# A change to a kernel

A Trainium2 kernel in Tile. Each change is traced through the code before it is run; then its result is given, and at the end why.

## The inputs

From the reference program:

~~~python
D_MODEL = 1024
BATCH = 1
SEQ = 2048
DEPTH = 1
CHUNK = 64
N_MIXERS = 3
PLE_DIM = 256
D_FF = 4 * D_MODEL
NORM_EPS = 1e-6
SSM_GROUP = 16
SSM_GROUPS = D_MODEL // SSM_GROUP
SSM_STATE = 64
DT_MIN = 1e-3
DT_MAX = 1e-1
CONV_WIDTH = 3
FOX_HEAD_DIM = 64
FOX_HEADS = D_MODEL // FOX_HEAD_DIM
Q_BLOCK = 128
N_SSM_LAYERS = len(range(0, DEPTH, N_MIXERS))
N_CONV_LAYERS = len(range(1, DEPTH, N_MIXERS))
N_FOX_LAYERS = len(range(2, DEPTH, N_MIXERS))
kernel_name = "interleaved_s5_shortconv_fox_trunk"
_drawn_inputs = setup_inputs
def setup_inputs(seed: int = 0) -> dict:
    key = jax.random.key(seed)
    ks = jax.random.split(key, 26)
    f32 = jnp.float32
    nrm = lambda k, shape, s: jax.random.normal(k, shape, f32) * s
    gain = lambda k, shape: 1.0 + 0.05 * jax.random.normal(k, shape, f32)
    ns, nc, nf = N_SSM_LAYERS, N_CONV_LAYERS, N_FOX_LAYERS
    G, P, H = SSM_GROUPS, SSM_STATE, SSM_GROUP
    lam_im_init = jnp.broadcast_to(jnp.arange(P, dtype=f32) * math.pi, (ns, G, P))
    return {
        "x": nrm(ks[0], (BATCH, SEQ, D_MODEL), 1.0),
        "p": nrm(ks[1], (DEPTH, BATCH, SEQ, PLE_DIM), 1.0),
        "norm_mix": gain(ks[2], (DEPTH, D_MODEL)),
        "norm_ffn": gain(ks[3], (DEPTH, D_MODEL)),
        "norm_ple": gain(ks[4], (DEPTH, D_MODEL)),
        "norm_final": gain(ks[5], (D_MODEL,)),
        "ssm_lam_re": -0.5 + 0.01 * jax.random.normal(ks[6], (ns, G, P), f32),
        "ssm_lam_im": lam_im_init + 0.01 * jax.random.normal(ks[7], (ns, G, P), f32),
        "ssm_log_dt": jax.random.uniform(ks[8], (ns, G), f32, math.log(DT_MIN), math.log(DT_MAX)),
        "ssm_b_re": nrm(ks[9], (ns, G, P, H), (2 * H) ** -0.5),
        "ssm_b_im": nrm(ks[10], (ns, G, P, H), (2 * H) ** -0.5),
        "ssm_c_re": nrm(ks[11], (ns, G, H, P), (2 * P) ** -0.5),
        "ssm_c_im": nrm(ks[12], (ns, G, H, P), (2 * P) ** -0.5),
        "ssm_d": nrm(ks[13], (ns, D_MODEL), 1.0),
        "ssm_w_glu": nrm(ks[14], (ns, D_MODEL, 2 * D_MODEL), D_MODEL ** -0.5),
        "conv_w_in": nrm(ks[15], (nc, D_MODEL, 3 * D_MODEL), D_MODEL ** -0.5),
        "conv_w": nrm(ks[16], (nc, CONV_WIDTH, D_MODEL), CONV_WIDTH ** -0.5),
        "conv_w_out": nrm(ks[17], (nc, D_MODEL, D_MODEL), D_MODEL ** -0.5),
        "fox_w_in": nrm(ks[18], (nf, D_MODEL, 3 * D_MODEL + FOX_HEADS), D_MODEL ** -0.5),
        "fox_b_f": 3.0 + 0.5 * jax.random.normal(ks[19], (nf, FOX_HEADS), f32),
        "fox_w_out": nrm(ks[20], (nf, D_MODEL, D_MODEL), D_MODEL ** -0.5),
        "mlp_w1": nrm(ks[21], (DEPTH, D_MODEL, D_FF), D_MODEL ** -0.5),
        "mlp_w2": nrm(ks[22], (DEPTH, D_FF, D_MODEL), D_FF ** -0.5),
        "ple_w": nrm(ks[23], (DEPTH, PLE_DIM, D_MODEL), PLE_DIM ** -0.5),
        "ple_gate_w": nrm(ks[24], (DEPTH, D_MODEL, D_MODEL), D_MODEL ** -0.5),
    }
def setup_inputs(seed=0):
    import zlib
    import numpy as np
    out = dict(_drawn_inputs(seed))
    spreads = {}
    factors = {'norm_mix': 2.73,
     'norm_ple': 26.102,
     'ssm_lam_re': 64.0,
     'ssm_log_dt': 2.669,
     'ssm_b_re': 10.042,
     'ssm_b_im': 9.838,
     'ssm_c_re': 3.74,
     'ssm_c_im': 10.011}
    for name, (base, spread) in spreads.items():
        noise = np.random.default_rng([zlib.crc32(name.encode()), seed]).standard_normal(out[name].shape)
        drawn = base * np.exp(spread * noise) if base else spread * noise
        out[name] = __import__('jax').numpy.asarray(drawn.astype(out[name].dtype))
    for name, factor in factors.items():
        out[name] = (out[name] * factor).astype(out[name].dtype)
    return out
~~~

## The kernel

This version passes the check below.

~~~python
import math
from contextlib import ExitStack
import concourse.bass as bass
import concourse.tile as tile
from concourse import mybir
from concourse.masks import make_identity
from concourse._compat import with_exitstack
F32 = mybir.dt.float32
F32R = mybir.dt.float32r
I32 = mybir.dt.int32
AF = mybir.ActivationFunctionType
ALU = mybir.AluOpType
PSUM = bass.MemoryType.PSUM
DRAM = bass.MemoryType.DRAM
P = 128
L = 2048
D = 1024
G = 64
H = 16
S = 64
T = 8
C = 128
HALF = T * C
KT = D // P
DFF = 4 * D
PLE = 256
EPS = 1e-6
NOCT = 8
MAGIC = 12582912.0
MANUAL = {mybir.EngineType.PE, mybir.EngineType.DVE, mybir.EngineType.Activation}
@with_exitstack
def trunk(
    ctx: ExitStack,
    tc: tile.TileContext,
    x: bass.AP,
    p: bass.AP,
    norm_mix: bass.AP,
    norm_ffn: bass.AP,
    norm_ple: bass.AP,
    norm_final: bass.AP,
    lam_re: bass.AP,
    lam_im: bass.AP,
    log_dt: bass.AP,
    b_re: bass.AP,
    b_im: bass.AP,
    c_re: bass.AP,
    c_im: bass.AP,
    d_skip: bass.AP,
    w_glu: bass.AP,
    w1: bass.AP,
    w2: bass.AP,
    ple_w: bass.AP,
    gate_w: bass.AP,
    out: bass.AP,
    dbg=None,
):
    nc = tc.nc
    pe, dve, act, pool, sp = nc.tensor, nc.vector, nc.scalar, nc.gpsimd, nc.sync
    def dump(name, ap):
        if dbg and name in dbg:
            sp.dma_start(out=dbg[name], in_=ap)
    xv = x[0].rearrange("(b c t) d -> b c t d", b=2, t=T)
    ov = out[0].rearrange("(b c t) d -> b c t d", b=2, t=T)
    pv = p[0, 0].rearrange("(b c t) d -> b c t d", b=2, t=T)
    def tt(o, a, b, op):
        return dve.tensor_tensor(out=o, in0=a, in1=b, op=op)
    def mul(o, a, b):
        return tt(o, a, b, ALU.mult)
    def add(o, a, b):
        return tt(o, a, b, ALU.add)
    def sub(o, a, b):
        return tt(o, a, b, ALU.subtract)
    def ts(o, a, s1, op0, s2=None, op1=None):
        if s2 is None:
            return dve.tensor_scalar(out=o, in0=a, scalar1=s1, scalar2=None, op0=op0)
        return dve.tensor_scalar(out=o, in0=a, scalar1=s1, scalar2=s2, op0=op0, op1=op1)
    def stt(o, a, s, b, op0, op1):
        return dve.scalar_tensor_tensor(out=o, in0=a, scalar=s, in1=b, op0=op0, op1=op1)
    def f32(ap):
        return ap.bitcast(F32)
    const = ctx.enter_context(tc.tile_pool(name="const", bufs=1))
    small = ctx.enter_context(tc.tile_pool(name="small", bufs=2))
    actp = ctx.enter_context(tc.tile_pool(name="actp", bufs=32))
    ps_tp = ctx.enter_context(tc.tile_pool(name="ps_tp", bufs=2, space=PSUM))
    ps_s5 = ctx.enter_context(tc.tile_pool(name="ps_s5", bufs=2, space=PSUM))
    ps_mm = ctx.enter_context(tc.tile_pool(name="ps_mm", bufs=4, space=PSUM))
    dram = ctx.enter_context(tc.tile_pool(name="dram", bufs=1, space=DRAM))
    w_d = dram.tile([NOCT, P, 8 * P], F32, name="w_d")
    v_d = dram.tile([NOCT, P, 8 * P], F32, name="v_d")
    k_d = dram.tile([G, H, 15 * H], F32, name="k_d")
    y_d = dram.tile([KT, 2, P, 512], F32, name="y_d")
    pp_d = dram.tile([2, T, P, D], F32, name="pp_d")
    ident = const.tile([P, P], F32, name="ident")
    make_identity(nc, ident)
    al = const.tile([P, 8, NOCT, 2, 2, 4], F32, name="al")
    carry = const.tile([P, 2, 32], F32, name="carry")
    dve.memset(carry, 0.0)
    g_ffn = const.tile([P, KT], F32, name="g_ffn")
    g_ple = const.tile([P, KT], F32, name="g_ple")
    def rstd_of(ss, n, name):
        v = small.tile([P, T], F32, tag="rs_v", name=f"v_{name}")[:, :n]
        ts(v, ss, 1.0 / D, ALU.mult, EPS, ALU.add)
        h = small.tile([P, T], I32, tag="rs_h", name=f"h_{name}")[:, :n]
        ts(h, v.bitcast(I32), 1, ALU.logical_shift_right)
        hf = small.tile([P, T], F32, tag="rs_f", name=f"hf_{name}")[:, :n]
        dve.tensor_copy(out=hf, in_=h)
        yi = small.tile([P, T], I32, tag="rs_i", name=f"yi_{name}")[:, :n]
        ts(yi, hf, -1.0, ALU.mult, 1597463007.0, ALU.add)
        y = yi.bitcast(F32)
        for k in range(3):
            q = small.tile([P, T], F32, tag="rs_q", name=f"q{k}_{name}")[:, :n]
            mul(q, y, y)
            stt(q, q, -0.5, v, ALU.mult, ALU.mult)
            y2 = small.tile([P, T], F32, tag=f"rs_y{k}", name=f"y{k}_{name}", bufs=4 if k == 2 else 2)[:, :n]
            stt(y2, q, 1.5, y, ALU.add, ALU.mult)
            y = y2
        return y
    def stat_loads(hb):
        tiles = []
        for t in range(T):
            for k in range(2):
                tl = actp.tile([P, 512], F32, tag="act", name=f"xld_{hb}_{t}_{k}")
                sp.dma_start(out=tl, in_=xv[hb, :, t, k * 512:(k + 1) * 512])
                tiles.append((t, k, tl))
        return tiles
    def stat_squares(hb, tiles):
        ss = small.tile([P, 2, T], F32, tag="ss", name=f"ss_{hb}")
        for t, k, tl in tiles:
            act.activation(tl, tl, AF.Square, accum_out=ss[:, k, t:t + 1])
        return ss
    def stat_rstd(hb, ss):
        s1 = small.tile([P, T], F32, tag="s1", name=f"s1_{hb}")
        add(s1, ss[:, 0], ss[:, 1])
        return rstd_of(s1[:, :], T, f"x{hb}")
    s5 = ExitStack()
    par = s5.enter_context(tc.tile_pool(name="par", bufs=1, side="right"))
    tmp = ExitStack()
    pr0 = tmp.enter_context(tc.tile_pool(name="pr0", bufs=1, side="right"))
    lamn = pr0.tile([G, 2, 2, S], F32, name="lamn")
    for d in range(2):
        sp.dma_start(out=lamn[:, 0, d], in_=lam_re[0])
        sp.dma_start(out=lamn[:, 1, d], in_=lam_im[0])
    ldt = pr0.tile([P, G], F32, name="ldt")
    sp.dma_start(out=ldt, in_=log_dt[0].partition_broadcast(P))
    bn = [pr0.tile([G, 2 * S, H], F32, name=f"bn{i}") for i in range(2)]
    cn = [pr0.tile([G, H, 2 * S], F32, name=f"cn{i}") for i in range(2)]
    for i, b in enumerate((b_re, b_im)):
        sp.dma_start(out=bn[i][:, 0:S], in_=b[0])
        pool.tensor_copy(out=bn[i][:, S:], in_=bn[i][:, 0:S])
    xs0 = stat_loads(0)
    for i, c in enumerate((c_re, c_im)):
        sp.dma_start(out=cn[i][:, :, 0:S], in_=c[0])
        pool.tensor_copy(out=cn[i][:, :, S:], in_=cn[i][:, :, 0:S])
    gmix = pr0.tile([P, D], F32, name="gmix")
    sp.dma_start(out=gmix, in_=norm_mix[0].partition_broadcast(P))
    dn = pr0.tile([H, 2, 4, 32], F32, name="dn")
    pool.memset(dn, 0.0)
    sp.dma_start(out=dn[:, 0, :, 0:H], in_=d_skip[0].rearrange("(j q h) -> j q h", q=4, h=H))
    sp.dma_start(out=dn[:, 1, :, 0:H], in_=norm_mix[0].rearrange("(j q h) -> j q h", q=4, h=H))
    gn = pr0.tile([KT, 2, P], F32, name="gn")
    sp.dma_start(out=gn[:, 0], in_=norm_ffn[0].rearrange("(k q) -> k q", q=P))
    sp.dma_start(out=gn[:, 1], in_=norm_ple[0].rearrange("(k q) -> k q", q=P))
    zpad = pr0.tile([P, KT, 7 * H], F32, name="zpad")
    pool.memset(zpad, 0.0)
    sp.dma_start(
        out=k_d[:].rearrange("(a b) h r -> (b h) a r", b=8)[:, :, 0:7 * H], in_=zpad)
    def ptile(name, shape=(P, G), dt=F32):
        return pr0.tile(list(shape), dt, name=name)
    tpl = ps_tp.tile([P, 2, G], F32, tag="tp", name="tp_lam")
    for i in range(2):
        pe.transpose(out=tpl[:, i], in_=lamn[:, i].rearrange("g d s -> g (d s)"),
                     identity=ident[0:G, 0:G])
    lam = ptile("lam", (P, 2, G))
    act.copy(lam, tpl)
    lr, li = lam[:, 0], lam[:, 1]
    tps = ps_tp.tile([P, 64], F32, tag="tp", name="tp_small")
    pe.transpose(out=tps[:, 0:16], in_=dn[:, 0].rearrange("j q h -> j (q h)"), identity=ident[0:H, 0:H])
    pe.transpose(out=tps[:, 16:32], in_=dn[:, 1].rearrange("j q h -> j (q h)"), identity=ident[0:H, 0:H])
    pe.transpose(out=tps[:, 32:40], in_=gn[:, 0], identity=ident[0:KT, 0:KT])
    pe.transpose(out=tps[:, 40:48], in_=gn[:, 1], identity=ident[0:KT, 0:KT])
    act.copy(g_ffn, tps[:, 32:40])
    act.copy(g_ple, tps[:, 40:48])
    dm = ptile("dm", (P, 2, H))
    act.copy(dm, tps[:, 0:32].rearrange("p (a b) -> p a b", a=2))
    dl = ptile("dl", (P, H))
    mul(dl, dm[:, 0], dm[:, 1])
    mask16 = ptile("mask16", (P, H))
    add(mask16, ident[:, 0:16], ident[:, 32:48])
    add(mask16, mask16, ident[:, 64:80])
    add(mask16, mask16, ident[:, 96:112])
    dg = par.tile([P, H, H], F32, name="dg")
    mul(dg, dl[:].unsqueeze(2).broadcast_to([P, H, H]), mask16[:].unsqueeze(1).broadcast_to([P, H, H]))
    LOG2E = 1.4426950408889634
    LN2_HI = 0.693145751953125
    LN2_LO = 1.4286067653301404e-06
    def exp_of(o, a, name):
        xc = ptile(f"xc_{name}")
        ts(xc, a, -87.0, ALU.max, 88.5, ALU.min)
        t = ptile(f"t_{name}")
        ts(t, xc, LOG2E, ALU.mult, MAGIC + 127.0, ALU.add)
        n = ptile(f"n_{name}")
        ts(n, t, MAGIC + 127.0, ALU.subtract)
        r = ptile(f"r_{name}")
        stt(r, n, -LN2_HI, xc, ALU.mult, ALU.add)
        stt(r, n, -LN2_LO, r, ALU.mult, ALU.add)
        q = ptile(f"q_{name}")
        ts(q, r, 1.0 / 5040, ALU.mult)
        for k in range(6, 0, -1):
            stt(q, q, 1.0 / math.factorial(k), r, ALU.add, ALU.mult)
        e = ptile(f"e_{name}", dt=I32)
        ts(e, t[:].bitcast(I32), 0x1FF, ALU.bitwise_and, 23, ALU.logical_shift_left)
        stt(o, q, 1.0, e[:].bitcast(F32), ALU.add, ALU.mult)
    dt = ptile("dt")
    exp_of(dt, ldt, "dt")
    th = ptile("th")
    mul(th, li, dt)
    la = ptile("la")
    mul(la, lr, dt)
    mag = ptile("mag")
    exp_of(mag, la, "mag")
    t_sc = ptile("t_sc")
    ts(t_sc, th, 2.0 / math.pi, ALU.mult, MAGIC, ALU.add)
    n_sc = ptile("n_sc")
    ts(n_sc, t_sc, MAGIC, ALU.subtract)
    r_sc = ptile("r_sc")
    stt(r_sc, n_sc, -1.5703125, th, ALU.mult, ALU.add)
    stt(r_sc, n_sc, -4.837512969970703e-4, r_sc, ALU.mult, ALU.add)
    stt(r_sc, n_sc, -7.549789948768648e-8, r_sc, ALU.mult, ALU.add)
    z_sc = ptile("z_sc")
    mul(z_sc, r_sc, r_sc)
    sn = ptile("sn")
    ts(sn, z_sc, -1.9515295891e-4, ALU.mult, 8.3321608736e-3, ALU.add)
    mul(sn, sn, z_sc)
    stt(sn, sn, -1.6666654611e-1, z_sc, ALU.add, ALU.mult)
    mul(sn, sn, r_sc)
    add(sn, sn, r_sc)
    cs = ptile("cs")
    ts(cs, z_sc, 2.443315711809948e-5, ALU.mult, -1.388731625493765e-3, ALU.add)
    mul(cs, cs, z_sc)
    stt(cs, cs, 4.166664568298827e-2, z_sc, ALU.add, ALU.mult)
    stt(cs, cs, -0.5, z_sc, ALU.add, ALU.mult)
    ts(cs, cs, 1.0, ALU.add)
    qi = ptile("qi", dt=I32)
    fo = ptile("fo")
    go = ptile("go")
    ts(qi, t_sc[:].bitcast(I32), 1, ALU.bitwise_and)
    dve.tensor_copy(out=fo, in_=qi)
    ts(go, fo, -1.0, ALU.mult, 1.0, ALU.add)
    t_c1 = ptile("t_c1")
    ts(t_c1, t_sc, 1.0, ALU.add)
    sg = []
    for i, src in enumerate((t_sc, t_c1)):
        si = ptile(f"si{i}", dt=I32)
        ts(si, src[:].bitcast(I32), 2, ALU.bitwise_and)
        sf = ptile(f"sf{i}")
        dve.tensor_copy(out=sf, in_=si)
        sm = ptile(f"sm{i}")
        ts(sm, sf, -1.0, ALU.mult, 1.0, ALU.add)
        sgm = ptile(f"sgm{i}")
        mul(sgm, sm, mag)
        sg.append(sgm)
    pw_r = par.tile([P, 9, G], F32, name="pw_r")
    pw_i = par.tile([P, 9, G], F32, name="pw_i")
    pool.memset(pw_r[:, 0], 1.0)
    pool.memset(pw_i[:, 0], 0.0)
    a_r, a_i = pw_r[:, 1], pw_i[:, 1]
    u1, u2, u3, u4 = ptile("u1"), ptile("u2"), ptile("u3"), ptile("u4")
    mul(u1, sn, go)
    mul(u2, cs, fo)
    mul(u3, cs, go)
    mul(u4, sn, fo)
    add(u1, u1, u2)
    add(u3, u3, u4)
    mul(a_i, u1, sg[0])
    mul(a_r, u3, sg[1])
    nr = ptile("nr")
    ts(nr, a_r, -1.0, ALU.add)
    dn1, dn2, rden = ptile("dn1"), ptile("dn2"), ptile("rden")
    mul(dn1, lr, lr)
    mul(dn2, li, li)
    add(dn1, dn1, dn2)
    dve.reciprocal(out=rden, in_=dn1)
    m1, m2, m3, m4 = ptile("m1"), ptile("m2"), ptile("m3"), ptile("m4")
    mul(m1, nr, lr)
    mul(m2, a_i, li)
    mul(m3, a_i, lr)
    mul(m4, nr, li)
    add(m1, m1, m2)
    sub(m3, m3, m4)
    c1, c2 = ptile("c1"), ptile("c2")
    mul(c1[0:S], m1[0:S], rden[0:S])
    mul(c1[S:P], m3[S:P], rden[S:P])
    stt(c2[0:S], m3[0:S], -1.0, rden[0:S], ALU.mult, ALU.mult)
    mul(c2[S:P], m1[S:P], rden[S:P])
    z1 = par.tile([P, G + 1, H], F32, name="z1")
    z2 = par.tile([P, G, H], F32, name="z2")
    y1 = par.tile([P, G, H], F32, name="y1")
    y2 = par.tile([P, G, H], F32, name="y2")
    zt = pr0.tile([P, G, H], F32, name="zt")
    zm = z1[:, 0:G]
    pool.memset(z1[:, G], 0.0)
    def dup_t(src_of, i, hh):
        ps = ps_mm.tile([P, 8, G], F32, tag="mm", name=f"bc_{i}_{hh}")
        for h in range(8):
            pe.transpose(out=ps[:, h], in_=src_of(hh * 8 + h), identity=ident[0:G, 0:G])
        return ps[:].rearrange("p h g -> p g h")
    for i, (cc, dst) in enumerate(((c1, zm), (c2, zt))):
        for hh in range(2):
            ps = dup_t(lambda h: bn[i][:, :, h], i, hh)
            hs = slice(hh * 8, hh * 8 + 8)
            mul(dst[:, :, hs], cc[:].unsqueeze(2).broadcast_to([P, G, 8]), ps)
    add(zm, zm, zt)
    mul(zm, zm, gmix[:].rearrange("p (g h) -> p g h", h=H))
    act.activation(z2[0:S], z1[S:P, 0:G], AF.Copy, scale=-1.0)
    act.activation(z2[S:P], z1[0:S, 0:G], AF.Copy)
    for hh in range(2):
        hs = slice(hh * 8, hh * 8 + 8)
        ps = dup_t(lambda h: cn[0][:, h, :], 2, hh)
        act.activation(y1[0:S, :, hs], ps[0:S], AF.Copy)
        act.activation(y2[S:P, :, hs], ps[S:P], AF.Copy, scale=-1.0)
        ps = dup_t(lambda h: cn[1][:, h, :], 3, hh)
        act.activation(y1[S:P, :, hs], ps[S:P], AF.Copy, scale=-1.0)
        act.activation(y2[0:S, :, hs], ps[0:S], AF.Copy, scale=-1.0)
    for lo, n in ((1, 1), (2, 2), (4, 4)):
        q1 = pr0.tile([P, 4, G], F32, tag="q1", name=f"q1_{lo}", bufs=2)[:, :n]
        q2 = pr0.tile([P, 4, G], F32, tag="q2", name=f"q2_{lo}", bufs=2)[:, :n]
        q3 = pr0.tile([P, 4, G], F32, tag="q3", name=f"q3_{lo}", bufs=2)[:, :n]
        q4 = pr0.tile([P, 4, G], F32, tag="q4", name=f"q4_{lo}", bufs=2)[:, :n]
        ar, ai = pw_r[:, 1:n + 1], pw_i[:, 1:n + 1]
        br = pw_r[:, lo:lo + 1].broadcast_to([P, n, G])
        bi = pw_i[:, lo:lo + 1].broadcast_to([P, n, G])
        mul(q1, ar, br)
        mul(q2, ai, bi)
        mul(q3, ar, bi)
        mul(q4, ai, br)
        sub(pw_r[:, lo + 1:lo + 1 + n], q1, q2)
        add(pw_i[:, lo + 1:lo + 1 + n], q3, q4)
    def pair(k, kind, r):
        return al[:, k, :, kind, r]
    sq = [small.tile([P, NOCT, 4], F32, name=f"sq{i}", bufs=1) for i in range(2)]
    for e in range(2):
        ls = slice(e * S, e * S + S)
        pr = pw_r[ls, 8].rearrange("p (o i e) -> p e o i", e=2, i=4)[:, e]
        pi = pw_i[ls, 8].rearrange("p (o i e) -> p e o i", e=2, i=4)[:, e]
        pool.tensor_copy(out=pair(0, 0, 0)[ls], in_=pr)
        pool.tensor_copy(out=pair(0, 1, 0)[ls], in_=pi)
    for k in range(8):
        r, i_ = pair(k, 0, 0), pair(k, 1, 0)
        pool.tensor_copy(out=pair(k, 0, 1), in_=r)
        pool.tensor_scalar(out=pair(k, 1, 1), in0=i_, scalar1=-1.0, scalar2=None, op0=ALU.mult)
        if k < 7:
            pool.tensor_tensor(out=sq[0], in0=r, in1=r, op=ALU.mult)
            pool.tensor_tensor(out=sq[1], in0=i_, in1=i_, op=ALU.mult)
            pool.tensor_tensor(out=pair(k + 1, 0, 0), in0=sq[0], in1=sq[1], op=ALU.subtract)
            pool.tensor_tensor(out=sq[0], in0=r, in1=i_, op=ALU.mult)
            pool.tensor_scalar(out=pair(k + 1, 1, 0), in0=sq[0], scalar1=2.0, scalar2=None, op0=ALU.mult)
    tmp.close()
    class Octet:
        def __init__(self, o, hb, sb, nb, rstd, sink):
            self.o, self.hb, self.sb, self.nb, self.rstd, self.sink = o, hb, sb, nb, rstd, sink
            self.g0, self.nm = 8 * o, f"{hb}_{o}"
        def tile(self, name, shape, tag=None):
            tag = tag or name
            return self.sb.tile(list(shape), F32, tag=tag, name=f"{name}_{self.nm}", bufs=self.nb.get(tag, 1))
        def norm(self):
            o = self.o
            xl = self.tile("xl", (P, T, P))
            sp.dma_start(out=xl, in_=xv[self.hb, :, :, o * P:(o + 1) * P])
            self.xn = self.tile("xn", (P, 8, T, H))
            for t in range(T):
                act.activation(self.xn[:, :, t], xl[:, t].rearrange("p (g h) -> p g h", h=H), AF.Copy,
                               scale=self.rstd[:, t:t + 1])
            if self.hb:
                self.wm = self.tile("wm", (P, 8, P))
                sp.dma_start(out=self.wm[:].rearrange("p g m -> p (g m)"), in_=w_d[o])
        def turn(self):
            self.u = self.tile("u", (P, 8, C))
            for k in range(2):
                ps = ps_tp.tile([P, 4, C], F32, tag="tp", name=f"tpu_{self.nm}_{k}")
                for j in range(4):
                    pe.transpose(out=ps[:, j], in_=self.xn[:, 4 * k + j].rearrange("p t h -> p (t h)"),
                                 identity=ident)
                act.copy(self.u[:, 4 * k:4 * k + 4], ps)
        def powers(self, pw, sl):
            return pw[:, sl, self.g0:self.g0 + 8].rearrange("p k g -> p g k").unsqueeze(3).broadcast_to([P, 8, 8, H])
        def spread(self, z):
            return z[:, self.g0:self.g0 + 8].unsqueeze(2).broadcast_to([P, 8, 8, H])
        def make_w(self):
            rv = slice(7, None, -1)
            gm = self.tile("gm", (P, 8, 8, H))
            ga = self.tile("ga", (P, 8, 8, H))
            mul(gm, self.powers(pw_r, rv), self.spread(z1))
            mul(ga, self.powers(pw_i, rv), self.spread(z2))
            add(gm, gm, ga)
            self.gm = gm
        def turn_w(self):
            gm = self.gm
            self.wm = self.tile("wm", (P, 8, P))
            for k in range(2):
                ps = ps_tp.tile([P, 4, P], F32, tag="tp", name=f"tpw_{self.nm}_{k}")
                for j in range(4):
                    pe.transpose(out=ps[:, j], in_=gm[:, 4 * k + j].rearrange("p s h -> p (s h)"),
                                 identity=ident)
                act.copy(self.wm[:, 4 * k:4 * k + 4], ps)
            sp.dma_start(out=w_d[self.o], in_=self.wm[:].rearrange("p g m -> p (g m)"))
        def make_v(self):
            o, g0 = self.o, self.g0
            self.vm = vm = self.tile("vm", (P, 8, 8, H))
            if self.hb:
                sp.dma_start(out=vm[:].rearrange("p g k h -> p (g k h)"), in_=v_d[o])
            else:
                va = self.tile("va", (P, 8, 8, H), tag="ga")
                mul(vm, self.powers(pw_r, slice(1, 9)), self.spread(y1))
                mul(va, self.powers(pw_i, slice(1, 9)), self.spread(y2))
                add(vm, vm, va)
                sp.dma_start(out=v_d[o], in_=vm[:].rearrange("p g k h -> p (g k h)"))
        def make_k(self):
            o, g0 = self.o, self.g0
            if self.hb == 0:
                vm = self.vm
                kp = ps_mm.tile([P, 2, P], F32, tag="mm", name=f"kp_{self.nm}")
                for j in range(2):
                    for q in range(4):
                        g = g0 + 4 * j + q
                        lhs = z1[:, g:g + 2].rearrange("p g h -> p (g h)")
                        qs = slice(32 * q, 32 * q + 32)
                        pe.matmul(out=kp[qs, j, 0:H], lhsT=lhs, rhs=y1[:, g], start=True, stop=True,
                                  tile_position=(0, 32 * q))
                        pe.matmul(out=kp[qs, j, H:P], lhsT=lhs,
                                  rhs=vm[:, 4 * j + q, 0:7].rearrange("p k h -> p (k h)"), start=True, stop=True,
                                  tile_position=(0, 32 * q))
                kt = self.tile("kt", (P, 2, P))
                act.copy(kt, kp)
                add(kt[:, :, 0:H], kt[:, :, 0:H], dg[:, 2 * o:2 * o + 2])
                for q in range(4):
                    sp.dma_start(
                        out=k_d[g0:g0 + 8].rearrange("(j q) h r -> q h j r", q=4)[q, :, :, 7 * H:],
                        in_=kt[32 * q:32 * q + H])
            self.mm = self.tile("mm", (P, 8, P))
            for s in range(T):
                sp.dma_start(
                    out=self.mm[s * H:(s + 1) * H],
                    in_=k_d[g0:g0 + 8].rearrange("g h r -> h g r")[:, :, (7 - s) * H:(7 - s) * H + P])
        def sums(self):
            self.xs = self.tile("xs", (P, 2, 4, C))
            sr = [ps_s5.tile([P, 4, C], F32, tag="s5", name=f"s{c}_{self.nm}") for c in range(2)]
            for c in range(2):
                for i in range(4):
                    for e in range(2):
                        pe.matmul(out=sr[c][e * S:(e + 1) * S, i], lhsT=self.wm[:, 2 * i + e, c * S:(c + 1) * S],
                                  rhs=self.u[:, 2 * i + e], start=True, stop=True)
                act.copy(self.xs[:, c], sr[c])
        def scan(self):
            xs, o, i0 = self.xs, self.o, 4 * self.o
            self.es = es = self.tile("es", (P, 2, 4, C))
            tm = self.tile("tm", (P, 16 * (C // 2)))
            def amul(k, src, n):
                t_ = tm[:, :16 * n].rearrange("p (a n) -> p a n", n=n)
                a_ = al[:, k, o].rearrange("p a r i -> p (a r i)").unsqueeze(2).broadcast_to([P, 16, n])
                s_ = src.rearrange("p r i c -> p (r i) c").unsqueeze(1).broadcast_to([P, 2, 8, n])
                mul(t_, a_, s_)
                t4 = tm[:, :16 * n].rearrange("p (a r i n) -> p a r i n", a=2, r=2, i=4)
                return t4[:, 0], t4[:, 1, ::-1]
            for k in range(6 if self.hb else 7):
                l = 1 << k
                t1, t2 = amul(k, xs[:, :, :, l - 1::2 * l], C // (2 * l))
                yield
                dst = xs[:, :, :, 2 * l - 1::2 * l]
                add(dst, dst, t1)
                yield
                add(dst, dst, t2)
                yield
            e0 = es[:, :, :, 0:1]
            cr = carry[:, :, i0:i0 + 4].unsqueeze(3)
            pool.tensor_copy(out=e0, in_=cr)
            if self.hb == 0:
                pool.tensor_copy(out=cr, in_=xs[:, :, :, C - 1:C])
            for k in range(6, -1, -1):
                l = 1 << k
                t1, t2 = amul(k, es[:, :, :, 0::2 * l], C // (2 * l))
                yield
                dst = es[:, :, :, l::2 * l]
                add(dst, t1, xs[:, :, :, l - 1::2 * l])
                yield
                add(dst, dst, t2)
                yield
        def stack(self):
            xs, es = self.xs, self.es
            dd = xs[:].rearrange("p r i c -> p (r i c)").rearrange("p (i e c) -> p i e c", i=4, e=2)
            for e in range(2):
                for c in range(2):
                    act.copy(dd[c * S:(c + 1) * S, :, e], es[e * S:(e + 1) * S, c])
            self.dd = dd.rearrange("p i e c -> p (i e) c")
        def outs(self):
            self.ym = self.tile("ym", (P, T, P), tag="xn" if self.hb else "ym")
            for k in range(2):
                ps = ps_mm.tile([P, 4, T, H], F32, tag="mm", name=f"y_{self.nm}_{k}")
                for j in range(4):
                    gl = 4 * k + j
                    o_ = ps[:, j].rearrange("p t h -> p (t h)")
                    pe.matmul(out=o_, lhsT=self.dd[:, gl], rhs=self.vm[:, gl].rearrange("p k h -> p (k h)"),
                              start=True, stop=False)
                    pe.matmul(out=o_, lhsT=self.u[:, gl], rhs=self.mm[:, gl], start=False, stop=True)
                act.activation(self.ym[:, :, 64 * k:64 * k + 64].rearrange("p t (g h) -> p g t h", h=H), ps,
                               AF.Gelu_apprx_tanh)
        def back(self):
            for k in range(2):
                ps = ps_tp.tile([P, 4, C], F32, tag="tp", name=f"tpy_{self.nm}_{k}")
                for j in range(4):
                    pe.transpose(out=ps[:, j], in_=self.ym[:, 4 * k + j], identity=ident)
                self.sink(self.o, k, ps[:].rearrange("p t c -> p (t c)"))
    def together(gens):
        gens = list(gens)
        while gens:
            gens = [g for g in gens if next(g, StopIteration) is not StopIteration]
    ah, al_ = {}, {}
    def new_act(kt, th, nm):
        ah[kt, th] = actp.tile([P, 512], F32R, tag="act", name=f"ah_{nm}_{kt}_{th}")
        al_[kt, th] = actp.tile([P, 512], F32R, tag="act", name=f"al_{nm}_{kt}_{th}")
        return ah[kt, th], al_[kt, th]
    def split(h_, l_, src):
        act.copy(h_, src)
        sub(l_, src, f32(h_))
    def sink0(kt, th, ps):
        h_, l_ = new_act(kt, th, "y0")
        split(h_[:], l_[:], ps)
    class Ple:
        wh, wl = {}, {}
        def __init__(self, hb, th):
            self.hb, self.th, self.nm = hb, th, f"{hb}_{th}"
        @classmethod
        def weights(cls):
            for k in range(2):
                for dh in range(2):
                    raw = actp.tile([P, 512], F32, tag="act", name=f"plw_{k}_{dh}")
                    sp.dma_start(out=raw, in_=ple_w[0, k * P:(k + 1) * P, dh * 512:(dh + 1) * 512])
                    cls.wh[k, dh] = actp.tile([P, 512], F32R, tag="act", name=f"plwh_{k}_{dh}")
                    cls.wl[k, dh] = actp.tile([P, 512], F32R, tag="act", name=f"plwl_{k}_{dh}")
                    split(cls.wh[k, dh][:], cls.wl[k, dh][:], raw)
        def load(self):
            self.pl = [actp.tile([P, 2, PLE], F32, tag="act", name=f"pl_{self.nm}_{j}") for j in range(2)]
            for j in range(2):
                sp.dma_start(out=self.pl[j], in_=pv[self.hb, :, 4 * self.th + 2 * j:4 * self.th + 2 * j + 2])
        def turn(self):
            self.h, self.lo = [], []
            for k in range(2):
                ps = ps_mm.tile([P, 4, C], F32, tag="mm", name=f"tpp_{self.nm}_{k}")
                for t in range(4):
                    pe.transpose(out=ps[:, t], in_=self.pl[t // 2][:, t % 2, k * P:(k + 1) * P], identity=ident)
                h_ = actp.tile([P, 512], F32R, tag="act", name=f"ph_{self.nm}_{k}")
                f_ = actp.tile([P, 512], F32, tag="act", name=f"pf_{self.nm}_{k}")
                pf = ps[:].rearrange("p t c -> p (t c)")
                act.copy(h_, pf)
                act.copy(f_, pf)
                self.h.append(h_)
                self.lo.append(f_)
        def rest(self):
            for k in range(2):
                l_ = actp.tile([P, 512], F32R, tag="act", name=f"plo_{self.nm}_{k}")
                sub(l_, self.lo[k], f32(self.h[k][:]))
                self.lo[k] = l_
        def product(self):
            wh, wl = self.wh, self.wl
            for t in range(4):
                cs_ = slice(t * C, t * C + C)
                for dh in range(2):
                    ps = ps_mm.tile([P, 512], F32, tag="mm", name=f"pp_{self.nm}_{t}_{dh}")
                    for k in range(2):
                        pe.matmul(out=ps, lhsT=self.h[k][:, cs_], rhs=wh[k, dh], start=k == 0, stop=False)
                        pe.matmul(out=ps, lhsT=self.h[k][:, cs_], rhs=wl[k, dh], start=False, stop=False)
                        pe.matmul(out=ps, lhsT=self.lo[k][:, cs_], rhs=wh[k, dh], start=False, stop=k == 1)
                    o_ = sp0.tile([P, 512], F32, tag="po", name=f"po_{self.nm}_{t}_{dh}", bufs=2)
                    act.copy(o_, ps)
                    sp.dma_start(out=pp_d[self.hb, 4 * self.th + t, :, dh * 512:(dh + 1) * 512], in_=o_)
    sp0 = s5.enter_context(tc.tile_pool(name="s5p", bufs=1, side="right"))
    nb0 = dict(u=4, vm=4, mm=3, xs=4, es=2, tm=2, xl=2)
    NP = NOCT // 2
    ples = [Ple(j // 2, j % 2) for j in range(4)]
    with tc.manual_schedule(engines=MANUAL):
        rs0 = stat_rstd(0, stat_squares(0, xs0))
        octs = [Octet(o, 0, sp0, nb0, rs0, sink0) for o in range(NOCT)]
        pairs = [octs[2 * k:2 * k + 2] for k in range(NP)]
        def each(k, *names):
            if 0 <= k < NP:
                for name in names:
                    for q in pairs[k]:
                        getattr(q, name)()
        for q in pairs[0]:
            q.make_w()
            q.norm()
            q.turn()
            q.turn_w()
            q.sums()
        Ple.weights()
        xs1 = stat_loads(1)
        for k in range(NP + 1):
            each(k - 1, "stack", "outs")
            each(k, "make_v")
            if k + 1 < NP:
                pairs[k + 1][0].make_w()
            each(k - 1, "back")
            each(k, "make_k")
            each(k + 1, "norm", "turn")
            if k + 1 < NP:
                pairs[k + 1][0].turn_w()
                pairs[k + 1][1].make_w()
                pairs[k + 1][1].turn_w()
            each(k + 1, "sums")
            for j in (2 * k - 2, 2 * k - 1):
                if 0 <= j < 4:
                    ples[j].product()
            for j in (2 * k, 2 * k + 1):
                if j < 4:
                    ples[j].load()
                    ples[j].turn()
            if k == 0:
                ss1 = stat_squares(1, xs1)
            if k < NP:
                together(q.scan() for q in pairs[k])
            if k == 0:
                rs1 = stat_rstd(1, ss1)
            for j in (2 * k, 2 * k + 1):
                if j < 4:
                    ples[j].rest()
    dump("ah", f32(ah[0, 0][:]))
    dump("al", f32(al_[0, 0][:]))
    s5.close()
    if dbg:
        return
    xp = ctx.enter_context(tc.tile_pool(name="xp", bufs=8, reuse_waits="tile"))
    rawp = ctx.enter_context(tc.tile_pool(name="rawp", bufs=3, side="right", reuse_waits="tile"))
    wp = ctx.enter_context(tc.tile_pool(name="wp", bufs=22, side="right", reuse_waits="tile"))
    tp_ = ctx.enter_context(tc.tile_pool(name="tp_", bufs=3, reuse_waits="tile"))
    xt = {}
    def load_x(hb):
        for t in range(T):
            xt[hb, t] = xp.tile([P, D], F32, tag="x", name=f"x{hb}_{t}")
            sp.dma_start(out=xt[hb, t], in_=xv[hb, :, t])
    load_x(0)
    def tmp_tile(nm, n=512):
        return tp_.tile([P, 512], F32, tag="t", name=nm)[:, :n]
    def weight(srcs, nm):
        raw = rawp.tile([P, 512], F32, tag="raw", name=f"raw_{nm}")
        w = 512 // len(srcs)
        for i, src in enumerate(srcs):
            sp.dma_start(out=raw[:, i * w:(i + 1) * w] if len(src.shape) == 2
                         else raw[:].rearrange("p (a b) -> p a b", a=src.shape[1]), in_=src)
        h_ = wp.tile([P, 512], F32R, tag="w", name=f"wh_{nm}")
        l_ = wp.tile([P, 512], F32R, tag="w", name=f"wl_{nm}")
        split(h_[:], l_[:], raw)
        return h_, l_
    def mm3(ps, lh, ll, rh, rl, first, last):
        pe.matmul(out=ps, lhsT=lh, rhs=rh, start=first, stop=False)
        pe.matmul(out=ps, lhsT=lh, rhs=rl, start=False, stop=False)
        pe.matmul(out=ps, lhsT=ll, rhs=rh, start=False, stop=last)
    def half_rstd(hb, th, nm):
        ss = small.tile([P, 2, 4], F32, tag="ss2", name=f"ss_{nm}")
        for t in range(4):
            for k in range(2):
                junk = tmp_tile(f"jk_{nm}_{t}_{k}")
                act.activation(junk, xt[hb, 4 * th + t][:, k * 512:(k + 1) * 512], AF.Square,
                               accum_out=ss[:, k, t:t + 1])
        s1 = small.tile([P, 4], F32, tag="ss1", name=f"s1_{nm}")
        add(s1, ss[:, 0], ss[:, 1])
        return rstd_of(s1[:, :], 4, nm)
    def transposed(hb, th, gain, nm):
        for k in range(KT):
            ps = ps_tp.tile([P, 4, C], F32, tag="tp", name=f"tpx_{nm}_{k}_{th}")
            for t in range(4):
                pe.transpose(out=ps[:, t], in_=xt[hb, 4 * th + t][:, k * P:(k + 1) * P], identity=ident)
            h_, l_ = new_act(k, th, nm)
            pf = ps[:].rearrange("p t c -> p (t c)")
            act.activation(h_, pf, AF.Copy, scale=gain[:, k:k + 1])
            stt(l_, pf, gain[:, k:k + 1], f32(h_[:]), ALU.mult, ALU.subtract)
    def glu(hb, between, mid=lambda: None):
        wv = w_glu[0].rearrange("(k q) (s m) -> k q s m", q=P, s=2)
        def piece(blk, k):
            return weight([wv[k, :, :, blk * 256:blk * 256 + 256]], f"glu_{hb}_{blk}_{k}")
        def finish_step(blk, t, ps):
            sg_ = tmp_tile(f"sg_{hb}_{blk}_{t}", 256)
            act.activation(sg_, ps[:, 1], AF.Tanh, scale=0.5)
            m_ = tmp_tile(f"gm_{hb}_{blk}_{t}", 256)
            stt(m_, sg_, 1.0, ps[:, 0], ALU.add, ALU.mult)
            xd = xt[hb, t][:, blk * 256:blk * 256 + 256]
            stt(xd, m_, 0.5, xd, ALU.mult, ALU.add)
        last = None
        wt = [piece(0, k) for k in range(KT)]
        mid()
        for blk in range(4):
            nxt = []
            for t in range(T):
                between(0)
                ps = ps_mm.tile([P, 2, 256], F32, tag="mm", name=f"glu_{hb}_{blk}_{t}")
                pf = ps[:].rearrange("p s m -> p (s m)")
                cs_ = slice((t % 4) * C, (t % 4) * C + C)
                for k in range(KT):
                    mm3(pf, ah[k, t // 4][:, cs_], al_[k, t // 4][:, cs_], wt[k][0], wt[k][1], k == 0, k == KT - 1)
                if last:
                    finish_step(*last)
                last = blk, t, ps
                between(1)
                if blk < 3:
                    ks = (t,) if t < 3 else range(3, KT) if t == T - 1 else ()
                    nxt += [piece(blk + 1, k) for k in ks]
            wt = nxt
        finish_step(*last)
    def mlp(hb, ap_):
        for th in range(2):
            transposed(hb, th, g_ffn, f"f{hb}")
        rs2 = []
        for th in range(2):
            r = half_rstd(hb, th, f"f{hb}_{th}")
            r2 = small.tile([P, 4], F32, tag="r2", name=f"r2_{hb}_{th}", bufs=4)
            mul(r2, r, r)
            rs2.append(r2)
        NG = DFF // 256
        def up(g):
            at = {}
            wt = [weight([w1[0, 2 * k * P:2 * (k + 1) * P, g * 256:(g + 1) * 256].rearrange("(a q) f -> q a f", q=P)],
                         f"w1_{hb}_{g}_{k}") for k in range(KT // 2)]
            for f in range(2):
                for th in range(2):
                    ps = ps_mm.tile([P, 512], F32, tag="mm", name=f"up_{hb}_{g}_{f}_{th}")
                    for k in range(KT):
                        o_ = (k % 2) * 256 + f * P
                        wh_, wl_ = (w[:, o_:o_ + P] for w in wt[k // 2])
                        mm3(ps, wh_, wl_, ah[k, th], al_[k, th], k == 0, k == KT - 1)
                    r = ap_.tile([P, 512], F32, tag="ra", name=f"r_{hb}_{g}_{f}_{th}", bufs=4)
                    act.activation(r, ps, AF.Relu)
                    a_ = ap_.tile([P, 512], F32, tag="ra", name=f"a_{hb}_{g}_{f}_{th}", bufs=4)
                    stt(a_, ps, 0.0, r, ALU.max, ALU.mult)
                    h_ = ap_.tile([P, 512], F32R, tag="at", name=f"ath_{hb}_{g}_{f}_{th}")
                    l_ = ap_.tile([P, 512], F32R, tag="at", name=f"atl_{hb}_{g}_{f}_{th}")
                    split(h_[:], l_[:], a_)
                    at[f, th] = h_, l_
            return at
        def down(g, at):
            wt = {(f, dh): weight([w2[0, g * 256 + f * P:g * 256 + (f + 1) * P, dh * 512:(dh + 1) * 512]],
                                  f"w2_{hb}_{g}_{f}_{dh}") for dh in range(2) for f in range(2)}
            for t in range(T):
                cs_ = slice((t % 4) * C, (t % 4) * C + C)
                for dh in range(2):
                    ps = ps_mm.tile([P, 512], F32, tag="mm", name=f"dn_{hb}_{g}_{t}_{dh}")
                    for f in range(2):
                        h_, l_ = at[f, t // 4]
                        mm3(ps, h_[:, cs_], l_[:, cs_], wt[f, dh][0], wt[f, dh][1], f == 0, f == 1)
                    xd = xt[hb, t][:, dh * 512:(dh + 1) * 512]
                    stt(xd, ps, rs2[t // 4][:, t % 4:t % 4 + 1], xd, ALU.mult, ALU.add)
        prev = up(0)
        for g in range(NG):
            nxt = up(g + 1) if g + 1 < NG else None
            down(g, prev)
            prev = nxt
    def gate(hb, ap_):
        rs3 = []
        for th in range(2):
            transposed(hb, th, g_ple, f"g{hb}")
            r = half_rstd(hb, th, f"g{hb}_{th}")
            r2 = small.tile([P, 4], F32, tag="r2", name=f"r3_{hb}_{th}", bufs=4)
            ts(r2, r, 0.5, ALU.mult)
            rs3.append(r2)
        for dh in range(2):
            wt = [weight([gate_w[0, k * P:(k + 1) * P, dh * 512:(dh + 1) * 512]], f"gw_{hb}_{dh}_{k}")
                  for k in range(KT)]
            for t in range(T):
                cs_ = slice((t % 4) * C, (t % 4) * C + C)
                pp = ap_.tile([P, 512], F32, tag="at", name=f"ppl_{hb}_{dh}_{t}")
                sp.dma_start(out=pp, in_=pp_d[hb, t, :, dh * 512:(dh + 1) * 512])
                ps = ps_mm.tile([P, 512], F32, tag="mm", name=f"gt_{hb}_{dh}_{t}")
                for k in range(KT):
                    mm3(ps, ah[k, t // 4][:, cs_], al_[k, t // 4][:, cs_], wt[k][0], wt[k][1], k == 0, k == KT - 1)
                sg_ = tmp_tile(f"gs_{hb}_{dh}_{t}")
                act.activation(sg_, ps, AF.Tanh, scale=rs3[t // 4][:, t % 4:t % 4 + 1])
                stt(pp, sg_, 1.0, pp, ALU.add, ALU.mult)
                xd = xt[hb, t][:, dh * 512:(dh + 1) * 512]
                stt(xd, pp, 0.5, xd, ALU.mult, ALU.add)
                if dh == 1:
                    finish(hb, t)
    def finish(hb, t):
        xd = xt[hb, t]
        ss = small.tile([P, 2], F32, tag="ss3", name=f"ss_o{hb}_{t}")
        for k in range(2):
            junk = tmp_tile(f"jk_o{hb}_{t}_{k}")
            act.activation(junk, xd[:, k * 512:(k + 1) * 512], AF.Square, accum_out=ss[:, k:k + 1])
        s1 = small.tile([P, 1], F32, tag="s13", name=f"s1_o{hb}_{t}")
        add(s1, ss[:, 0:1], ss[:, 1:2])
        r = rstd_of(s1[:, :], 1, f"o{hb}_{t}")
        for k in range(2):
            ks = slice(k * 512, (k + 1) * 512)
            stt(xd[:, ks], xd[:, ks], r[:, 0:1], g_fin[:, ks], ALU.mult, ALU.mult)
            sp.dma_start(out=ov[hb, :, t, ks], in_=xd[:, ks])
    sb1 = ExitStack()
    sp1 = sb1.enter_context(tc.tile_pool(name="s5q", bufs=1, reuse_waits="tile"))
    def sink1(kt, th, ps):
        st = sp1.tile([P, 512], F32, tag="st", name=f"st_{kt}_{th}", bufs=2)
        act.copy(st, ps)
        sp.dma_start(out=y_d[kt, th], in_=st)
    nb1 = dict(u=2, xs=2)
    o1 = [Octet(o, 1, sp1, nb1, rs1, sink1) for o in range(NOCT)]
    plan = {}
    def scan_part(o, n):
        if not hasattr(o1[o], "gen"):
            o1[o].gen = o1[o].scan()
        for _ in range(n):
            next(o1[o].gen, None)
    for o in range(NOCT):
        b_ = 1 + 13 * o // 4
        for at_, ph_, what in ((b_ - 1, 1, "norm"), (b_, 0, "turn"), (b_ + 1, 0, "sums"), (b_ + 1, 1, "make_v"),
                               (b_ + 1, 1, "make_k"), (b_ + 1, 1, 13), (b_ + 2, 1, 13), (b_ + 3, 1, 99),
                               (b_ + 3, 1, "stack"), (b_ + 5, 0, "outs"), (b_ + 5, 1, "back")):
            plan.setdefault((at_, ph_), []).append((o, what))
    step = [0]
    def mixer1(ph_):
        for o, what in plan.get((step[0], ph_), []):
            if isinstance(what, int):
                scan_part(o, what)
            else:
                getattr(o1[o], what)()
        step[0] += ph_
    with tc.manual_schedule(engines=MANUAL):
        glu(0, mixer1)
        while step[0] <= max(plan)[0]:
            mixer1(0)
            mixer1(1)
    sb1.close()
    ap_ = ctx.enter_context(tc.tile_pool(name="ap_", bufs=16, reuse_waits="tile"))
    g_fin = ap_.tile([P, D], F32, name="g_fin", bufs=1)
    sp.dma_start(out=g_fin, in_=norm_final.partition_broadcast(P))
    mlp(0, ap_)
    gate(0, ap_)
    load_x(1)
    def load_y(th):
        for k in range(KT):
            raw = rawp.tile([P, 512], F32, tag="raw", name=f"raw_y_{k}_{th}")
            sp.dma_start(out=raw, in_=y_d[k, th])
            h_, l_ = new_act(k, th, "y1")
            split(h_[:], l_[:], raw)
    load_y(0)
    glu(1, lambda ph_: None, lambda: load_y(1))
    mlp(1, ap_)
    gate(1, ap_)
_INS = ['x', 'p', 'norm_mix', 'norm_ffn', 'norm_ple', 'norm_final', 'ssm_lam_re', 'ssm_lam_im',
        'ssm_log_dt', 'ssm_b_re', 'ssm_b_im', 'ssm_c_re', 'ssm_c_im', 'ssm_d', 'ssm_w_glu',
        'mlp_w1', 'mlp_w2', 'ple_w', 'ple_gate_w']
_OUTS = [((1, 2048, 1024), 'float32')]
def kernel(**inputs):
    import numpy as _np
    import concourse.bacc as _bacc
    import concourse.tile as _tile
    from concourse import mybir as _mybir
    from concourse.bass_utils import run_bass_kernel_spmd as _run
    nc = _bacc.Bacc("TRN2", target_bir_lowering=False, num_devices=1)
    arrays, args = {}, []
    for name in _INS:
        a = _np.ascontiguousarray(inputs[name])
        arrays[f"in_{name}_dram"] = a
        args.append(nc.dram_tensor(f"in_{name}_dram", a.shape, _mybir.dt.from_np(a.dtype), kind="ExternalInput").ap())
    for i, (shape, dtype) in enumerate(_OUTS):
        dt = _mybir.dt.from_np(_np.dtype(dtype))
        args.append(nc.dram_tensor(f"out_{i}_dram", shape, dt, kind="ExternalOutput").ap())
    with _tile.TileContext(nc) as tc:
        trunk(tc, *args)
    r = _run(nc, [arrays], core_ids=[0])
    return r.results[0]["out_0_dram"]
~~~

## The check

Each version is built for the chip and then run in the instruction-level simulator with its race detector on. The run must end, and the outputs must be finite and agree with the reference within bounds. A version can fail by a data race, a semaphore race, a deadlock, NaN or inf, wrong values, a read of memory that it has not written, or a refusal by the build. The simulator fills memory that was never written with NaN and refuses most reads of bytes that still belong to an earlier tile. Tile gives a tile its slot at its first write; tiles of one tag take their slots in the order in which the code first writes them, while other ready work may be reordered; a deadlock over slots is found when the kernel is built.

## Change 1, to the kernel above

~~~diff
--- before.py
+++ after.py
@@ -146,11 +146,11 @@
     cn = [pr0.tile([G, H, 2 * S], F32, name=f"cn{i}") for i in range(2)]
     for i, b in enumerate((b_re, b_im)):
         sp.dma_start(out=bn[i][:, 0:S], in_=b[0])
-        pool.tensor_copy(out=bn[i][:, S:], in_=bn[i][:, 0:S])
+        act.copy(bn[i][:, S:], bn[i][:, 0:S])
     xs0 = stat_loads(0)
     for i, c in enumerate((c_re, c_im)):
         sp.dma_start(out=cn[i][:, :, 0:S], in_=c[0])
-        pool.tensor_copy(out=cn[i][:, :, S:], in_=cn[i][:, :, 0:S])
+        act.copy(cn[i][:, :, S:], cn[i][:, :, 0:S])
     gmix = pr0.tile([P, D], F32, name="gmix")
     sp.dma_start(out=gmix, in_=norm_mix[0].partition_broadcast(P))
     dn = pr0.tile([H, 2, 4, 32], F32, name="dn")
@@ -573,7 +573,7 @@
                     act.copy(o_, ps)
                     sp.dma_start(out=pp_d[self.hb, 4 * self.th + t, :, dh * 512:(dh + 1) * 512], in_=o_)
     sp0 = s5.enter_context(tc.tile_pool(name="s5p", bufs=1, side="right"))
-    nb0 = dict(u=4, vm=4, mm=3, xs=4, es=2, tm=2, xl=2)
+    nb0 = dict(u=4, vm=4, mm=3, xs=4, es=2, tm=2, xl=2, kt=2, ym=2)
     NP = NOCT // 2
     ples = [Ple(j // 2, j % 2) for j in range(4)]
     with tc.manual_schedule(engines=MANUAL):
@@ -585,43 +585,51 @@
                 for name in names:
                     for q in pairs[k]:
                         getattr(q, name)()
-        for q in pairs[0]:
-            q.make_w()
-            q.norm()
-            q.turn()
-            q.turn_w()
-            q.sums()
+        pairs[0][0].make_w()
+        pairs[0][0].norm()
+        pairs[0][0].turn_w()
+        pairs[0][0].turn()
+        pairs[0][1].make_w()
+        pairs[0][0].sums()
+        pairs[0][1].norm()
+        pairs[0][1].turn_w()
+        pairs[0][1].turn()
+        pairs[0][1].sums()
         Ple.weights()
         xs1 = stat_loads(1)
         for k in range(NP + 1):
-            each(k - 1, "stack", "outs")
+            each(k - 1, "stack")
+            more = k + 1 < NP
+            if more:
+                pairs[k + 1][0].make_w()
+            if k:
+                pairs[k - 1][0].outs()
+            if more:
+                pairs[k + 1][0].turn_w()
+            if k:
+                pairs[k - 1][1].outs()
             each(k, "make_v")
-            if k + 1 < NP:
-                pairs[k + 1][0].make_w()
+            if more:
+                pairs[k + 1][1].make_w()
             each(k - 1, "back")
             each(k, "make_k")
-            each(k + 1, "norm", "turn")
-            if k + 1 < NP:
-                pairs[k + 1][0].turn_w()
-                pairs[k + 1][1].make_w()
+            if more:
                 pairs[k + 1][1].turn_w()
-            each(k + 1, "sums")
-            for j in (2 * k - 2, 2 * k - 1):
-                if 0 <= j < 4:
-                    ples[j].product()
-            for j in (2 * k, 2 * k + 1):
-                if j < 4:
-                    ples[j].load()
-                    ples[j].turn()
+            js = (2 * k - 2, 2 * k - 1) if k in (1, 2) else ()
+            for j in js:
+                ples[j].load()
+                ples[j].turn()
+            for j in js:
+                ples[j].rest()
+            each(k + 1, "norm", "turn", "sums")
+            for j in js:
+                ples[j].product()
             if k == 0:
                 ss1 = stat_squares(1, xs1)
             if k < NP:
                 together(q.scan() for q in pairs[k])
             if k == 0:
                 rs1 = stat_rstd(1, ss1)
-            for j in (2 * k, 2 * k + 1):
-                if j < 4:
-                    ples[j].rest()
     dump("ah", f32(ah[0, 0][:]))
     dump("al", f32(al_[0, 0][:]))
     s5.close()
~~~

### Trace

1. The diff, in order.
- The `bn` and `cn` duplicate copies move from `pool.tensor_copy` to `act.copy`. Shapes are `[64, 64, 16]` and `[64, 16, 64]`, SBUF to SBUF.
- `nb0` gains `kt=2, ym=2`.
- The prologue puts `turn_w` before `turn`, and places `make_w` of octet 1 between `turn` and `sums` of octet 0.
- The k loop interleaves `make_w`/`turn_w` of the next pair with `outs`. `make_w` of the second octet comes after `make_v`, and its `turn_w` after `make_k`.
- The Ple load, turn, rest and product steps now all fall in k = 1 and k = 2.
- `norm`, `turn` and `sums` of the next pair come after both `turn_w` calls.

2. Are the moved copies legal on ScalarE? Each reads the half `0:S` of `bn[i]` or `cn[i]`, filled by the `sp.dma_start` on the preceding line, and writes the disjoint half `S:` on the same 64 partitions. ScalarE reads and writes SBUF. The first reader is `dup_t`, later in the code, and Tile orders it by the access history. These copies stand outside `manual_schedule`. Nothing fails here.

3. Do two more `ym` and `kt` slots fit? In bytes per partition:
- const: 512 + 4096 + 256 + 32 + 32 = 4928.
- small: about 1408.
- actp: 32 × 2048 = 65536.
- par: 1024 + 2304 + 2304 + 4160 + 3 × 4096 = 22080.
- s5p: xl 8192, xn 4096, u 16384, gm 4096, ga 4096, wm 4096, vm 16384, kt 2048, mm 12288, xs 16384, es 8192, tm 8192, ym 8192, po 4096, which is 116736.

The sum is 210688. The Trainium skill's SBUF page gives about 208 KiB usable. The sum stays about 2,100 below, so it fits unless the builder reserves more than that. The printed lines show no such reserve.

4. The prologue, with one-slot tags `gm`, `xn` and `wm`. Octet 0 runs `make_w` (gm0), `norm` (xn0), `turn_w` (PE reads gm0, ACT writes wm0), then `turn` (PE reads xn0, ACT writes u0). Octet 1's `make_w` writes gm1, and PE's reads of gm0 stand earlier. `sums` of octet 0 reads wm0. Then `norm` writes xn1 after PE's reads of xn0, and `turn_w` writes wm1 after `sums` of octet 0. Each release stands earlier in the code than the write that needs it. The prologue runs through.

5. The actp slots in the Ple move. `Ple.weights` holds 8 tiles after its raws are freed, and `xs1` holds 16 until `stat_squares` at k = 0. At k = 1 `back` adds 8 (pair 0), giving 16 held. Two Ples then load 4 tiles; `turn` adds 8, and `rest` takes 4 more as it frees 4 `pf` tiles. The peak stays at 32 or less, because the `pl` tiles are freed by their transposes, which precede on PE. At k = 2 `back` adds 8, giving 24 held. Ples 2 and 3 then need: load 4 (28), and turn of Ple 2 adds 4 (32) while its `pl` tiles are freed by its own transposes. Turn of Ple 3 needs slots as `pl` of Ple 2 is freed (2), then its own.

6. Step 5's k = 2 count needs care. The first `turn` call writes `ph` and `pf` for k = 0 (30), then k = 1 (32), and PE's transposes of k = 1 free Ple 2's two `pl` tiles (30). Ple 3's `turn` writes two for k = 0 (32). Its k = 1 transposes go to a `ps_mm` slot (4 exist), freeing its two `pl` tiles (30), and ACT writes two more (32). `rest` then needs a new `plo` before its `pf` is freed. Is anything free by then? Held: 8 weights, 16 ah/al, 8 ph/pf, which is 32. The `sub` into `plo` reads `pf` and needs a 33rd slot. The only other holders are `ah`/`al`, kept until `glu`, and weights and `ph`, kept until `product`, which is later on PE and itself reads `plo`. This would be a second cycle. It stands at k = 2, so anything at k = 0 is met before it.

7. Now `wm` in the k loop. Which count does it have? `tile` uses `bufs=self.nb.get(tag, 1)`, and `nb0` has no `wm`, so there is one slot. Take k = 0, pair 1 = octets 2 and 3. The written order is:
- `pairs[1][0].turn_w()`: PE transposes gm2, ACT copies into wm2.
- `make_v`, `make_w` of octet 3, `make_k` of pair 0.
- `pairs[1][1].turn_w()`: PE transposes gm3 into two `tp` slots, ACT `act.copy(self.wm[:, 4 * k:4 * k + 4], ps)` makes the first write of wm3.
- `each(k + 1, "norm", "turn", "sums")`.

wm3 needs wm2's slot. The last reader of wm2 is `sums` of octet 2, `lhsT=self.wm[:, 2 * i + e, ...]`, on PE. Can PE reach it? Before it in PE order stands `turn` of octet 2, whose transposes read `self.xn`. xn2 is written by `act.activation(self.xn[:, :, t], ...)` in `norm`, which on ACT stands after the wm3 copy.

8. The ring closes: ACT is at the wm3 copy, waiting for `sums` of octet 2. PE is at `turn` of octet 2, waiting for xn2, which ACT writes later. Could the scheduler move `norm` ahead? `MANUAL` names PE, DVE and Activation, and the loop is inside `tc.manual_schedule(engines=MANUAL)`, so the printed code asks for written order on both engines. Does the order before the change have the same ring? There `norm` and `turn` preceded both `turn_w` calls, and PE went from octet 3's `turn_w` transposes straight to `sums` of octet 2. That needed only wm2, u2 and the two `s5` slots, all obtainable before the wm3 copy. The change removed that escape.

9. Remaining places. `ym=2` lets both `outs` run before `back`. `gm` of octet 3 is written after PE's reads of gm2, which need only `tp` slots. The `kt`, `mm` and `vm` tags have slots for both tiles of pair 0 at k = 0. No unordered access appears, since Tile places the waits.

10. Weighing. The space is close but fits. The one-slot `wm` with `norm`/`turn` moved between the second `turn_w` and `sums` gives a cycle between ACT and PE at k = 0. It is certain if manual order is strict, and the actp count at k = 2 gives a second one. The forecast is a deadlock over slots, found when the kernel is built.

Verdict before the run: it deadlocks (chance of passing: 6 in 100).

### Result

The version deadlocked.

~~~text
DeadlockException: Deadlock detected!
Tile es_0_2_1571 (needed by I-1617, InstTensorCopy from kernel.py::475) is waiting for a slot of tag 'es' of pool 's5p' (bufs=2); all of that tag's slots are held by es_0_0_950, es_0_1_953.
Tile xl_0_4_1321 (needed by I-1322, InstDMACopy from kernel.py::368) is waiting for a slot of tag 'xl' of pool 's5p' (bufs=2); all of that tag's slots are held by xl_0_2_843, xl_0_3_854.
Tile wm_0_3_829 (needed by I-835, InstTensorCopy from kernel.py::404) is waiting for a slot of tag 'wm' of pool 's5p' (bufs=1); all of that tag's slots are held by wm_0_2_732.
If the tiles on a line above must be live at the same time, raise bufs= for their tag or give some of them another tag.
  line 869, in kernel: with _tile.TileContext(nc) as tc:
~~~

## Trying a fix

Steps 7 and 8 found it: wm_0_3 (I-835, bufs=1) waits for wm_0_2; the xl_0_4 and es_0_2 lines follow. A second slot needs 4096 bytes, step 3 leaves about 2,100, so order must cure it. Step 6's actp cycle, 33 tiles against 32, is mended too.

~~~diff
--- before.py
+++ after.py
@@ -614,7 +614,5 @@
             each(k - 1, "back")
             each(k, "make_k")
-            if more:
-                pairs[k + 1][1].turn_w()
-            js = (2 * k - 2, 2 * k - 1) if k in (1, 2) else ()
+            js = {1: (0, 1, 2), 2: (3,)}.get(k, ())
             for j in js:
                 ples[j].load()
@@ -622,5 +620,9 @@
             for j in js:
                 ples[j].rest()
-            each(k + 1, "norm", "turn", "sums")
+            each(k + 1, "norm", "turn")
+            if more:
+                pairs[k + 1][0].sums()
+                pairs[k + 1][1].turn_w()
+                pairs[k + 1][1].sums()
             for j in js:
                 ples[j].product()
~~~

`sums` of octet 2 now precedes the wm3 copy on both engines, so `wm` needs one slot. In `actp`, k = 1 starts from 16 tiles, three Ples peak near 30, and `product` frees twelve; k = 2 starts from 24 and peaks at 29. Both stay under 32, and k = 4 ends at 32. The space total is unchanged at 210688. The remaining risks are that close total and another cycle hidden in manual order. Chance of passing: 85 in 100.

The patched version passed the check.

The run confirms that the slot deadlock is gone; the patched version was not run on a chip. The patch cures the fault. It gives up the early `turn_w` of the second octet of pairs 1 to 3 and moves Ple 2 to k = 1. "so order must cure it" is false: dropping the second `ym` or `xl` slot would also pay 4096 bytes. The `actp` hunk was not tested alone, so its need is not proven.

## Why change 1 failed

Under `manual_schedule`, a one-slot tag works only if the old tile's last reader can run without anything that the writing engine issues after the new tile's first write. The rule comes from the code's order and the build's message. Before the change `norm` and `turn` stood ahead of both `turn_w` calls, so `sums` of the first octet could free the single `wm` slot.

On a chip. The build stops while the instructions are being ordered, so no program exists and nothing reaches a chip.

The trace in hindsight. Steps 7 and 8 decided it, and the message's `wm` line confirms the ring they drew.

False intermediate counts: step 5 says "load 4 (28)" at k = 2, but the loop loads one Ple and turns it before the next, so it is 2 tiles (26). "turn of Ple 2 adds 4 (32)" is then 28, with its two `pl` tiles freed by its own transposes. Step 6 carries the same error: its first "(30)", and the "(30)" once the `pl` tiles are freed, for Ple 2, should both be 28, and the load of Ple 3 then brings 30. The end count of step 6 still holds: 8 weights + 16 `ah`/`al` + 4 `ph` + 4 `pf` = 32, and `plo` needs a 33rd. No run reached that second cycle, since the build stopped earlier.

By count the patched version does not have it: only Ple 3 is left at k = 2, where 24 + 2 `ph` + 2 `pf` + 2 `plo`, with a `pf` freed between the two `plo`, peaks at 29.

The result settles step 10's doubt whether the manual order is strict. The patched version has the same s5p total and was built, which settles step 3's doubt about the space.

To carry over. When steps are reordered under a manual schedule, check for each tag whose slots are all held, however many it has, that the last use of the tile whose slot is awaited does not wait for work that the writer's engine issues only after the new tile's first write.
